# A change to a kernel

A Trainium2 kernel in raw Bass. Each change is traced through the code before it is run; then its result is given, and at the end why.

## The inputs

From the reference program:

~~~python
D_MODEL = 1024
BATCH = 1
SEQ = 1024
DEPTH = 1
HEAD_DIM = 64
ROPE_THETA = 10000.0
NORM_EPS = 1e-6
NEG_INF = -1e30
BIG = 1e4
NSA_HEADS = 8
NSA_KV_HEADS = 2
NSA_GROUP = NSA_HEADS // NSA_KV_HEADS
CMP_BLOCK = 32
CMP_STRIDE = 16
CMP_HIDDEN = 256
SLC_BLOCK = 64
SLC_TOPN = 8
SLC_LOCAL = 2
WINDOW = 512
NSA_QCHUNK = 64
DSA_HEADS = 8
IDX_HEADS = 4
IDX_DIM = 64
DSA_TOPK_MAX = 256
DSA_QCHUNK = 128
D_FF = -(-8 * D_MODEL // (3 * 256)) * 256
IN_SPLIT = (
    NSA_HEADS * HEAD_DIM,
    NSA_KV_HEADS * HEAD_DIM,
    NSA_KV_HEADS * HEAD_DIM,
    NSA_KV_HEADS * HEAD_DIM,
    NSA_KV_HEADS * HEAD_DIM,
    NSA_KV_HEADS * HEAD_DIM,
    NSA_KV_HEADS * HEAD_DIM,
    3 * NSA_HEADS,
    DSA_HEADS * HEAD_DIM,
    HEAD_DIM,
    HEAD_DIM,
    IDX_HEADS * IDX_DIM,
    IDX_DIM,
    IDX_HEADS,
    2 * D_MODEL,
)
D_IN = sum(IN_SPLIT)
kernel_name = 'hybrid_nsa_dsa_gated_block'
_drawn_inputs = setup_inputs
def setup_inputs(seed: int = 0) -> dict:
    key = jax.random.key(seed)
    ks = jax.random.split(key, 17)
    f32 = jnp.float32
    def w(k, shape, fan_in):
        return jax.random.normal(k, shape, f32) * fan_in ** -0.5
    def gain(k, shape):
        return 1.0 + 0.05 * jax.random.normal(k, shape, f32)
    return {
        'x': jax.random.normal(ks[0], (BATCH, SEQ, D_MODEL), f32),
        'norm_mix': gain(ks[1], (DEPTH, D_MODEL)),
        'w_in': w(ks[2], (DEPTH, D_MODEL, D_IN), D_MODEL),
        'cmp_pos_k': 0.1 * jax.random.normal(ks[3], (DEPTH, CMP_BLOCK, HEAD_DIM), f32),
        'cmp_w1_k': w(ks[4], (DEPTH, CMP_BLOCK * HEAD_DIM, CMP_HIDDEN), CMP_BLOCK * HEAD_DIM),
        'cmp_w2_k': w(ks[5], (DEPTH, CMP_HIDDEN, HEAD_DIM), CMP_HIDDEN),
        'cmp_pos_v': 0.1 * jax.random.normal(ks[6], (DEPTH, CMP_BLOCK, HEAD_DIM), f32),
        'cmp_w1_v': w(ks[7], (DEPTH, CMP_BLOCK * HEAD_DIM, CMP_HIDDEN), CMP_BLOCK * HEAD_DIM),
        'cmp_w2_v': w(ks[8], (DEPTH, CMP_HIDDEN, HEAD_DIM), CMP_HIDDEN),
        'w_branch_nsa': w(ks[9], (DEPTH, NSA_HEADS * HEAD_DIM, D_MODEL), NSA_HEADS * HEAD_DIM),
        'w_branch_dsa': w(ks[10], (DEPTH, DSA_HEADS * HEAD_DIM, D_MODEL), DSA_HEADS * HEAD_DIM),
        'w_out': w(ks[11], (DEPTH, D_MODEL, D_MODEL), D_MODEL),
        'norm_ffn': gain(ks[12], (DEPTH, D_MODEL)),
        'w_gate': w(ks[13], (DEPTH, D_MODEL, D_FF), D_MODEL),
        'w_up': w(ks[14], (DEPTH, D_MODEL, D_FF), D_MODEL),
        'w_down': w(ks[15], (DEPTH, D_FF, D_MODEL), D_FF),
        'norm_final': gain(ks[16], (D_MODEL,)),
    }
def setup_inputs(seed=0):
    import zlib
    import numpy as np
    out = dict(_drawn_inputs(seed))
    spreads = {}
    factors = {'norm_mix': 3.323, 'cmp_pos_k': 8.0, 'cmp_pos_v': 3.856, 'norm_ffn': 3.703}
    for name, (base, spread) in spreads.items():
        noise = np.random.default_rng([zlib.crc32(name.encode()), seed]).standard_normal(out[name].shape)
        drawn = base * np.exp(spread * noise) if base else spread * noise
        out[name] = __import__('jax').numpy.asarray(drawn.astype(out[name].dtype))
    for name, factor in factors.items():
        out[name] = (out[name] * factor).astype(out[name].dtype)
    return out
~~~

## The kernel

This version passes the check below. Parts that the changes do not touch are left out, as marked.

~~~python
from contextlib import ExitStack
import concourse.bass as bass
import numpy as np
from concourse import mybir
F32 = mybir.dt.float32
F32R = mybir.dt.float32r
BF16 = mybir.dt.bfloat16
I32 = mybir.dt.int32
ALU = mybir.AluOpType
ACT = mybir.ActivationFunctionType
X = mybir.AxisListType.X
P = 128
HD = 64
NEG = -1e30
BIG = 1e4
EPS = 1e-6
def nth(keys):
    return {k: n + 1 for n, k in enumerate(keys)}
def hybrid_block(nc, A, out, scratch):
    _, S, D = A["x"].shape
    FF = A["w_gate"].shape[2]
    NT, KT, FT = S // P, D // P, FF // P
    HALF, HT = S // 2, S // 2 // P
    H, KV, G = 8, 2, 4
    IH = 4
    TOPK = 256
    WIN = 512
    SLC, NSLC, TOPN = 64, S // 64, 8
    CSTR, CBLK = 16, 32
    NW = (S - CBLK) // CSTR + 1
    JP = CBLK // 2
    HH = A["cmp_w1_k"].shape[2] // P
    off = np.cumsum([0, 512, 128, 128, 128, 128, 128, 128, 24, 512, 64, 64, 256, 64, 4]).tolist()
    (_, o_kc, _, _, _, o_kwn, _, _, o_qb, o_kb, _, _, _, _, o_gm) = off
    IDX, QB, CMP, WKV, QA = "idx", "qb", "cmp", "win", "qa"
    ORDER = [IDX, QB, CMP, WKV, QA]
    COLS = {IDX: (o_kb, o_gm - o_kb), QB: (o_qb, 512), CMP: (o_kc, 512), WKV: (o_kwn, 280), QA: (0, 512)}
    ROPED = {IDX: [(0, 1), (128, 5)], QB: [(0, 8)], CMP: [(0, 2), (256, 2)], WKV: [(0, 2)], QA: [(0, 8)]}
    QBLK = {IDX: [(128, 4, 2)], QB: [(0, 8, 0)], CMP: [], WKV: [], QA: [(0, 8, 0)]}
    KBLK = {IDX: [(0, 0), (384, 6)], QB: [], CMP: [(256, 0), (320, 2)], WKV: [(0, 0), (64, 2)], QA: []}
    GROUPS = {IDX: [4, 4], QB: [4, 4], CMP: [4, 2], WKV: [4], QA: [4, 4]}
# ... lines 42 to 45 left out
    def sem(name):
        return ctx.enter_context(nc.semaphore(name))
    def sb(stack, name, shape, dt=F32):
        return stack.enter_context(nc.sbuf_tensor(name, shape, dt))
# ... lines 50 to 53 left out
    causal = sb(mix, "causal_bias", [P, S], BF16)
# ... lines 55 to 61 left out
    TK = list(range(TOPK // P, NT))
# ... lines 63 to 72 left out
    def score_of(i):
        return score[:, sc_at[i]:sc_at[i] + P * (i + 1)]
# ... lines 75 to 77 left out
    RAW, RING = 2, 4
    def ring_memory(stack, tag):
        return ([sb(stack, f"{tag}_raw{n}", [P, 1024]) for n in range(RAW)],
                [sb(stack, f"{tag}_hi{n}", [P, 1024], F32R) for n in range(RING)],
                [sb(stack, f"{tag}_lo{n}", [P, 1024], F32R) for n in range(RING)])
# ... lines 83 to 90 left out
    with ExitStack() as s:
        XR = 4
# ... lines 93 to 123 left out
    s_sb = [sb(work, f"s{n}", [P, S]) for n in range(2)]
    PR = 3
    p_sb = [sb(work, f"p{n}", [P, S]) for n in range(PR)]
    pT = [sb(work, f"pT{n}", [P, NT, P]) for n in range(2)]
    slcb = sb(work, "slc_bias", [P, KV, S])
# ... lines 129 to 131 left out
    c_p = sb(work, "c_p", [P, H, 64])
    c_pT = sb(work, "c_pT", [P, 4, P])
    c_st = sb(work, "c_st", [P, 4, H])
    pg = sb(work, "p_group", [P, KV, 68])
    bs = sb(work, "blk_score", [P, KV, NSLC])
    rk = sb(work, "rank", [P, KV, NSLC])
    cmp_a = sb(work, "cmp_above", [P, KV, NSLC, NSLC])
    cmp_b = sb(work, "cmp_equal", [P, KV, NSLC, NSLC])
    free_blk = sb(work, "blk_free", [P, NT, NSLC])
    set_blk = sb(work, "blk_set", [P, NT, NSLC])
    seen = sb(work, "row_sees_window", [P, 1])
    lower = sb(work, "lower_index", [P, NSLC, NSLC])
    nmax = sb(work, "nmax", [P, 3, NT, H])
    psum_p = sb(work, "psum_p", [P, 3, NT, H])
# ... lines 146 to 172 left out
    psA = ctx.enter_context(nc.psum_tensor("psA", [P, 4, 512], F32))
    psT = ctx.enter_context(nc.psum_tensor("psT", [P, 4, 512], F32))
    psA2 = psA[:].rearrange("p (a b) c -> p a (b c)", a=2)
    def chunk_items(src, first, width):
        return [[(src[:, 2 * n:2 * n + 2, first:first + width], 0, 2, width)] for n in range(KT // 2)]
    items1 = sum((chunk_items(w_in, *COLS[c]) for c in ORDER), [])
    NCH = len(items1)
# ... lines 180 to 194 left out
    Z_STEPS, G_STEPS = 8 * len(ORDER), 4 * KT
    free1 = [8 * (n // 4) + 7 if n < NCH else Z_STEPS + 2 * (n - NCH) + 1 for n in range(len(items1))]
    M_STEPS, O_STEPS, F_STEPS = 2 * KT, 2 * NT, FT
    free2 = [2 * j + 1 for j in range(KT)] + [M_STEPS + 8 * (n // 4) + 7 for n in range(8)]
    for t in range(2):
        at = M_STEPS + O_STEPS + 2 * F_STEPS * t
        free2 += [at + n // 2 for n in range(2 * FT)] + [at + FT + n for n in range(FT)]
    class Ring:
        def __init__(self, tag, items, free, raw, hi, lo):
            self.items, self.free, self.raw, self.hi, self.lo = items, free, raw, hi, lo
            self.gone = []
            self.raw_in = [sem(f"{tag}_raw_in{n}") for n in range(RAW)]
            self.hi_done, self.lo_done, self.freed = sem(f"{tag}_hi"), sem(f"{tag}_lo"), sem(f"{tag}_free")
            self.landed, total = [], [0] * RAW
            for n, parts in enumerate(items):
                total[n % RAW] += 16 * len(parts)
                self.landed.append(total[n % RAW])
        def due(self, step, depth):
            return [n for n in range(depth, len(self.items)) if self.free[n - depth] == step]
        def used(self, n):
            parts = self.items[n]
            return parts[-1][1] + parts[-1][2] * parts[-1][3]
        def load(self, sp, n):
            if n >= RAW:
                sp.wait_ge(self.lo_done, n - RAW + 1)
            for src, at, k, w in self.items[n]:
                dst = self.raw[n % RAW][:, at:at + k * w].rearrange("p (k w) -> p k w", k=k)
                sp.dma_start(dst, src).then_inc(self.raw_in[n % RAW], 16)
        def split_hi(self, act, n):
            act.wait_ge(self.raw_in[n % RAW], self.landed[n])
            if n >= RING:
                act.wait_ge(*self.gone[n - RING])
            u = self.used(n)
            nc.scalar.copy(self.hi[n % RING][:, 0:u], self.raw[n % RAW][:, 0:u]).then_inc(self.hi_done, 1)
        def split_lo(self, pool, n):
            pool.wait_ge(self.hi_done, n + 1)
            u = self.used(n)
            nc.gpsimd.tensor_tensor(self.lo[n % RING][:, 0:u], self.raw[n % RAW][:, 0:u],
                                    self.hi[n % RING][:, 0:u].bitcast(F32), ALU.subtract).then_inc(self.lo_done, 1)
        def parts(self, n, k):
            return tuple(x[n % RING][:, 0:self.used(n)].rearrange("p (k w) -> p k w", k=k)
                         for x in (self.hi, self.lo))
    w1 = Ring("w1", items1, free1, raw1, hi1, lo1)
    w2 = Ring("w2", items2, free2, raw2, hi2, lo2)
# ... lines 239 to 242 left out
    NA = 2 * NT
    LAST = len(zsteps) - 1
# ... lines 245 to 247 left out
        units += [("win", i, h) for h in range(H)] + [("slc", i, h) for h in range(H)]
    NU = len(units)
    units += [("dsa", i, h) for i in range(NT) for h in range(H)]
    BR = {"slc": 0, "win": 1, "dsa": 2}
    def keys_of(a, i):
        n = min(i + 1, WIN // P + 1) if a == "win" else i + 1
        return i + 1 - n, n
    def seg(n):
        return [(c, min(c + 512, n * P)) for c in range(0, n * P, 512)]
    T_LAG, V_LAG, F_LAG, Y_LAG = 2, 3, 4, 5
    STEPS6 = len(units) + Y_LAG + 1
    def at(u):
        return units[u] if 0 <= u < len(units) else (None, None, None)
    groups6, opened, taken = [], [], []
    for u in range(STEPS6):
        if u < NU and u % 16 == 0:
            opened.append(("cs", u // 16))
        if u < NU and u % 16 == 8:
            groups6.append(("cp", u // 16, 0))
# ... lines 267 to 277 left out
    g6 = {k: n for n, k in enumerate(groups6)}
    o6 = {k: n for n, k in enumerate(opened)}
    def by_act(key):
        return key[0] == "cp" or (key[0] == "p" and (key[1] + key[2]) % 2 == 0)
# ... lines 282 to 296 left out
    sq_done, var_done, sd_done, xs_done = sem("sq"), sem("var"), sem("sd"), sem("xs")
    xt_ps, xh_done, xl_done = sem("xt_ps"), sem("xh"), sem("xl")
    z_ps, z_out, rope_done = sem("z_ps"), sem("z_out"), sem("rope")
    bh_done, bl_done = sem("blk_hi"), sem("blk_lo")
    zt_ps, zt_out = sem("zt_ps"), sem("zt_out")
    spilled = [sem(f"spilled{n}") for n in range(2)]
    id_ps, relu_done, sc_done = sem("id_ps"), sem("relu"), sem("score_sum")
    g_ps, g_out = sem("g_ps"), sem("g_out")
    g_stored = [sem(f"g_stored{n}") for n in range(2)]
    dve_seq = sem("dve_seq")
    tk_done = sem("topk_bias")
    cw_in, cx_k, cx_v = sem("cw_in"), sem("cx_k"), sem("cx_v")
    ch_ps, ch_out, ck_ps, ck_hi, c_done = sem("ch_ps"), sem("ch_out"), sem("ck_ps"), sem("ck_hi"), sem("c_done")
    kT_in = sem("kT_in")
    q_in = [sem(f"q_in{n}") for n in range(2)]
    s_ps, s_done, p_done = sem("s_ps"), sem("s_done"), sem("p_done")
    t_ps, t_act, t_dve = sem("t_ps"), sem("t_act"), sem("t_dve")
    cs_ps, cs_out, ce_done, cp_done, sb_done = sem("cs_ps"), sem("cs_out"), sem("ce"), sem("cp"), sem("slc_bias_done")
    pv_ps, o_out, y_done, yh_done = sem("pv_ps"), sem("o_out"), sem("y_done"), sem("yh")
# ... lines 316 to 334 left out
    w2.gone = [(m_ps, 2 * j + 2) for j in range(KT)]
# ... lines 336 to 346 left out
    def tok(i):
        return slice(P * i, P * (i + 1))
    def heads(ap, n):
        return ap.rearrange("p (h d) -> p h d", h=n)
    N_CONST1 = 9
    N_CONST6 = N_CONST1 + 1 + 11
    def windows(eng, n, done):
        for g in range(KV):
            src = kcvcT[HD * g:HD * (g + 1), n, :].rearrange("p (c s) -> p s c", s=CSTR)
            for u in range(2):
                for j in range(2):
                    last = eng.tensor_tensor(
                        xc[n][HD * u:HD * (u + 1), 8 * j:8 * j + 8, g, 0:NW], src[:, u::2, j:j + NW],
                        posc[n][HD * g:HD * (g + 1), CSTR * j + u:CSTR * (j + 1):2].unsqueeze(2).to_broadcast([HD, 8, NW]),
                        ALU.add)
                    last.then_inc(done, 1)
    def evac_p(eng, copy, v, act_side):
        a, i, h = at(v)
        for g, (c0, c1) in enumerate(seg(keys_of(a, i)[1])):
            key = ("p", v, g)
            if by_act(key) != act_side:
                continue
            eng.wait_ge(t_ps, g6[key] + 1)
            if v >= 2:
                eng.wait_ge(pv_ps, v - 1)
            copy(pT[v % 2][:, c0 // P:c1 // P, :].rearrange("p k t -> p (k t)"), psT[:, g6[key] % 2, 0:c1 - c0])\
                .then_inc(t_act if act_side else t_dve, 1)
    @block.sync
    def _(sp):
        def load_x(i):
            if i >= XR:
                sp.wait_ge(xs_done, i - XR + 1)
            sp.dma_start(xr[i % XR][:], x_rows[i]).then_inc(x_in[i % XR], 16)
# ... lines 380 to 390 left out
        def spill(q):
            c, i = zsteps[q]
            if c == IDX:
                return
            sp.wait_ge(zt_out, turned[q, 0] if c in (CMP, WKV) else turned[q, 1])
            n = spills[q] - 1
            t = tq[n % 2]
            if c in (QA, QB):
                dst, src = qD["nsa" if c == QA else "dsa"][i], t[:].rearrange("p b t -> p (b t)")
            else:
                dst, src = kD["slc" if c == CMP else "win"][:, :, tok(i)], t[:, 0:4, :]
            sp.dma_start(dst, src.bitcast(F32)).then_inc(spilled[n % 2], 16)
# ... lines 403 to 433 left out
        for k in range(2 * NT):
            set_, i = ("nsa", k) if k < NT else ("dsa", k - NT)
            if k >= 2:
                sp.wait_ge(s_ps, 16 * (k - 1) if k <= NT + 1 else NU + 8 * (k - 1 - NT))
            sp.dma_start(qt[k % 2][:].rearrange("p h t -> p (h t)").bitcast(F32), qD[set_][i])\
                .then_inc(q_in[k % 2], 16)
        sp.wait_ge(pv_ps, len(units))
        sp.wait_ge(t_dve, len(dve_took))
        for n in range(RAW + RING):
            w2.load(sp, n)
        for m in range(M_STEPS):
            for n in w2.due(m, RAW + RING):
                w2.load(sp, n)
            if m >= 2:
                sp.wait_ge(m_done, m - 1)
            j, half = m // 2, m % 2
            for b in range(2):
                sp.dma_start(gl[m % 2][:, b, :], gD[KT * b + j, :, HALF * half:HALF * (half + 1)])\
                    .then_inc(gl_in[m % 2], 16)
        sp.wait_ge(m_done, M_STEPS)
        for o in range(O_STEPS):
            for n in w2.due(M_STEPS + o, RAW + RING):
                w2.load(sp, n)
            if o >= 2:
                sp.wait_ge(h_done, o - 1)
            n, i = o // NT, o % NT
            sp.dma_start(xl[o % 2], x_rows[i][:, 512 * n:512 * (n + 1)]).then_inc(xl_in[o % 2], 16)
        sp.wait_ge(h_done, O_STEPS)
        sp.dma_start(gain2[:], A["norm_ffn"][0:1, :].to_broadcast([P, D])).then_inc(gain_in, 16)
        for t in range(2):
            at_ = M_STEPS + O_STEPS + 2 * FT * t
            for f in range(FT):
                for n in w2.due(at_ + f, RAW + RING):
# ... lines 467 to 479 left out
    def _(pool):
        total = [0]
        def made(ins):
            ins.then_inc(consts, 1)
            total[0] += 1
            pool.wait_ge(consts, total[0])
        def select(ap, keep, fill, first, per_row, pattern):
            made(pool.affine_select(out=ap, in_=ap, compare_op=keep, fill=fill, base=first,
                                    pattern=pattern, channel_multiplier=per_row))
# ... lines 489 to 497 left out
        for n in range(len(items1)):
            w1.split_lo(pool, n)
        pool.wait_ge(cw_in, 16 * 10)
        pool.wait_ge(zt_out, len(turned))
        pool.wait_ge(z_out, Z_STEPS)
        made(pool.memset(xc[1][:, :, :, NW:64], 0.0))
        windows(nc.gpsimd, 1, cx_v)
        pool.wait_ge(c_done, 1)
        made(pool.memset(lower[:], 1.0))
        select(lower[:], ALU.is_gt, 0.0, 0, 0, [[1, NSLC], [-1, NSLC]])
        made(pool.memset(free_blk[:], 1.0))
        select(free_blk[:], ALU.is_ge, 0.0, -2 * SLC, 1, [[P, NT], [-SLC, NSLC]])
        made(pool.memset(free_blk[:, :, 0:1], 0.0))
        made(pool.memset(set_blk[:], BIG))
        select(set_blk[:], ALU.is_ge, NEG, 0, 1, [[P, NT], [-SLC, NSLC]])
        select(set_blk[:, :, 1:NSLC], ALU.is_gt, 0.0, 3 * SLC, -1, [[-P, NT], [SLC, NSLC - 1]])
        made(pool.memset(pg[:], 0.0))
        made(pool.memset(seen[:], 1.0))
        select(seen[:], ALU.is_ge, 0.0, 1 - CBLK, 1, [[0, 1]])
        for n in range(len(items2)):
            w2.split_lo(pool, n)
    @block.scalar
    def _(act):
        a_ = nc.scalar
        for b in range(2):
            for i in range(HT * b, HT * (b + 1)):
                act.wait_ge(x_in[i % XR], 16 * (i // XR + 1))
                if i >= 2:
                    act.wait_ge(sq_done, i - 1)
                a_.activation(blk[i % 2][:].rearrange("p b t -> p (b t)").bitcast(F32), xr[i % XR][:], ACT.Square,
                              accum_out=stat[:, 0, i:i + 1]).then_inc(sq_done, 1)
            act.wait_ge(var_done, b + 1)
            a_.activation(stat[:, 2, HT * b:HT * b + HT], stat[:, 1, HT * b:HT * b + HT], ACT.Sqrt).then_inc(sd_done, 1)
# ... lines 531 to 597 left out
        def stage2(first, stop):
            for q in range(first, stop + 2):
                if q < stop:
                    for n in w1.due(q, RING):
                        w1.split_hi(act, n)
                    z_evac(q)
                if first <= q - 1 < stop:
                    block_hi(q - 1)
                if first <= q - 2 < stop:
                    turned_out(q - 2)
        stage2(0, NT)
        for v, (i, h) in enumerate(iunits):
            act.wait_ge(id_ps, v + 1)
            ps = psA2[:, v % 2, 0:P * (i + 1)]
            a_.activation(ps, ps, ACT.Relu, scale=HD ** -0.5).then_inc(relu_done, 1)
        act.wait_ge(id_ps, len(iunits))
        stage2(NT, Z_STEPS)
# ... lines 615 to 625 left out
        for hh in range(HH):
            act.wait_ge(ch_ps, HH + hh + 1)
            for r in range(2):
                last = a_.activation(hid_v[:, hh, :, r, :], psA[:, HH + hh, 0:P].rearrange("p (g w) -> p g w", g=KV),
                                     ACT.Gelu_apprx_tanh)
            last.then_inc(ch_out, 1)
        act.wait_ge(ck_ps, 1)
        a_.copy(kcm[:, :, 0, :], psT[:, 0, 0:P].rearrange("p (g w) -> p g w", g=KV)).then_inc(ck_hi, 1)
        for u in range(STEPS6):
            if u < NU and u % 16 == 0:
                i = u // 16
                act.wait_ge(cs_out, i + 1)
                a_.activation(c_p[:], c_s[:], ACT.Exp, scale=HD ** -0.5).then_inc(ce_done, 1)
            a, i, h = at(u)
            if a:
                n = P * keys_of(a, i)[1]
                act.wait_ge(s_done, u + 1)
                if u >= PR:
                    b, j, _ = at(u - PR)
                    act.wait_ge(t_ps, g6["p", u - PR, len(seg(keys_of(b, j)[1])) - 1] + 1)
                a_.activation(p_sb[u % PR][:, 0:n], s_sb[u % 2][:, 0:n], ACT.Exp, scale=-1.0,
                              bias=nmax[:, BR[a], i, h:h + 1],
                              accum_out=psum_p[:, BR[a], i, h:h + 1]).then_inc(p_done, 1)
            if u < NU and u % 16 == 8:
                i = u // 16
                act.wait_ge(t_ps, g6["cp", i, 0] + 1)
                if i >= 1:
                    act.wait_ge(co_ps, i)
                a_.copy(c_pT[:].rearrange("p a t -> p (a t)"), psT[:, g6["cp", i, 0] % 2, :]).then_inc(t_act, 1)
            v = u - T_LAG
            a, i, h = at(v)
            if a:
                evac_p(act, a_.copy, v, True)
            a, i, h = at(u - Y_LAG)
            if a in ("slc", "dsa") and h == H - 1:
                key = ("y", a, i)
                act.wait_ge(t_ps, g6[key] + 1)
                a_.copy(yTh["dsa" if a == "dsa" else "nsa"][:, :, tok(i)],
                        psT[:, g6[key] % 2, :].rearrange("p (k t) -> p k t", k=4)).then_inc(yh_done, 1)
        for n in range(RING):
            w2.split_hi(act, n)
# ... lines 667 to 675 left out
        def norm_squares(r, t):
            for b in range(HT):
                if b >= 2:
                    act.wait_ge(hq_done, HT * r + b - 1)
                a_.activation(hn[b % 2][:], hrow[:, HT * t + b, :], ACT.Square, accum_out=hstat[:, r, 0, b:b + 1])\
                    .then_inc(hq_done, 1)
            act.wait_ge(hv_done, r + 1)
            a_.activation(hstat[:, r, 2, :], hstat[:, r, 1, :], ACT.Sqrt).then_inc(hd_done, 1)
        def turn_h(t):
            for n in range(8 * t, 8 * t + 8):
                b, g = n // 2 % HT, n % 2
                act.wait_ge(ht_ps, n + 1)
                if t and n == 8:
                    act.wait_ge(f_ps, FT)
                a_.copy(hTh[:, 4 * g:4 * g + 4, tok(b)], psT[:, n % 4, :].rearrange("p (k t) -> p k t", k=4))\
                    .then_inc(hh_done, 1)
        def act_hi(fc):
            act.wait_ge(af_done, fc + 1)
            if fc >= FT:
                act.wait_ge(d_ps, 8)
            a_.copy(aTh[:, fc % FT, :], af[fc % 2][:]).then_inc(ah_done, 1)
        act.wait_ge(h_done, O_STEPS)
        norm_squares(0, 0)
        turn_h(0)
# ... lines 700 to 727 left out
    def _(pe):
        def three(ps, pairs, start=True, stop=True):
            for n, ((ah, al), (bh, bl)) in enumerate(pairs):
                first, last = start and n == 0, stop and n == len(pairs) - 1
                pe.matmul(ps, ah, bh, start=first, stop=False)
                pe.matmul(ps, ah, bl, start=False, stop=False)
                mm = pe.matmul(ps, al, bh, start=False, stop=last)
            return mm
        def turn4(bank, blocks):
            for n, src in enumerate(blocks):
                mm = pe.transpose(bank[:, P * n:P * (n + 1)], src, ident[:])
            return mm
# ... lines 740 to 766 left out
        def z_turn(q):
            c, i = zsteps[q]
            pe.wait_ge(bl_done, q + 1)
            for g, n in enumerate(GROUPS[c]):
                k = turned[q, g]
                if k > 4:
                    pe.wait_ge(zt_out, k - 4)
                src = [blk[q % 2][:, 4 * g + b, :].bitcast(F32) for b in range(n)]
                if c == CMP and g == 1:
                    src = [kcvc[q % 2][:, P * b:P * (b + 1)] for b in range(2)]
                turn4(psT[:, (NA + k - 1) % 4, :], src).then_inc(zt_ps, 1)
        def stage2(first, stop):
            for q in range(first, stop + 2):
                if q < stop:
                    z_step(q)
                if first <= q - 2 < stop:
                    z_turn(q - 2)
        def scores(ps, q_, k_hi, k_lo, n):
            for c0, c1 in seg(n):
                pe.matmul(ps[:, c0:c1], q_, k_hi[:, c0:c1], start=True, stop=False)
                mm = pe.matmul(ps[:, c0:c1], q_, k_lo[:, c0:c1], start=False, stop=True)
            return mm
# ... lines 789 to 827 left out
        pe.wait_ge(c_done, 1)
        def group(key):
            n = g6[key]
            if n >= 2:
                before = groups6[n - 2]
                pe.wait_ge(*((t_act, act_took[before]) if by_act(before) else (t_dve, dve_took[before])))
            return psT[:, n % 2, :]
        def accumulator(key):
            n = o6[key]
            if n >= 2:
                pe.wait_ge(o_out, o_took[opened[n - 2]])
            return psT[:, 2 + n % 2, :]
        for u in range(STEPS6):
# ... lines 841 to 849 left out
            if u < NU and u % 16 == 8:
                i = u // 16
                pe.wait_ge(cp_done, i + 1)
                turn4(group(("cp", i, 0)), [c_p[:, 2 * n:2 * n + 2, :].rearrange("p a w -> p (a w)") for n in range(4)])\
                    .then_inc(t_ps, 1)
            if u < NU and u % 16 == 9:
                i = u // 16
                pe.wait_ge(t_act, act_took["cp", i, 0])
                bank = accumulator(("co", i))
                for n in range(4):
                    mm = pe.matmul(bank[:, P * n:P * (n + 1)], c_pT[:, n, :], vbd[:, 2 * n // G, :], start=True, stop=True)
                mm.then_inc(co_ps, 1)
            a, i, h = at(u)
            if a:
                if u == 0:
                    pe.wait_ge(kT_in, 32)
                if u >= 2:
                    pe.wait_ge(s_done, u - 1)
                k0, n = keys_of(a, i)
                cols = slice(P * k0, P * (k0 + n))
                if a == "dsa":
                    k = NT + i
                    pe.wait_ge(q_in[k % 2], 16 * (k // 2 + 1))
                    mm = scores(psA2[:, u % 2, :], qt[k % 2][:, h, :], kbT[:, 0, cols], kbT[:, 1, cols], n)
                else:
                    kk = kT[a]
                    mm = scores(psA2[:, u % 2, :], qt[i % 2][:, h, :], kk[:, h // G, 0, cols], kk[:, h // G, 1, cols], n)
                mm.then_inc(s_ps, 1)
            v = u - T_LAG
            a, i, h = at(v)
            if a:
                pe.wait_ge(p_done, v + 1)
                for g, (c0, c1) in enumerate(seg(keys_of(a, i)[1])):
                    turn4(group(("p", v, g)), [p_sb[v % PR][:, c:c + P] for c in range(c0, c1, P)]).then_inc(t_ps, 1)
            v = u - V_LAG
            a, i, h = at(v)
            if a:
                k0, n = keys_of(a, i)
                for g in range(len(seg(n))):
                    key = ("p", v, g)
                    pe.wait_ge(*((t_act, act_took[key]) if by_act(key) else (t_dve, dve_took[key])))
                bank = accumulator((a, i)) if h == 0 else psT[:, 2 + o6[a, i] % 2, :]
                for k in range(n):
# ... lines 893 to 899 left out
            if a in ("slc", "dsa") and h == H - 1:
                key = ("y", a, i)
                pe.wait_ge(*((y_done, i + 1) if a == "slc" else (o_out, o_took[key[1:]])))
                y = ya[(ysteps[key] - 1) % 2]
                turn4(group(key), [y[:, P * k:P * (k + 1)] for k in range(4)]).then_inc(t_ps, 1)
        pe.wait_ge(t_dve, len(dve_took))
        pe.wait_ge(s_done, len(units))
        for m in range(M_STEPS):
            j, half = m // 2, slice(HALF * (m % 2), HALF * (m % 2 + 1))
# ... lines 909 to 916 left out
            mm.then_inc(m_ps, 1)
        pe.wait_ge(ml_done, M_STEPS)
        pe.wait_ge(m_done, M_STEPS)
        for o in range(O_STEPS):
            n, i = o // NT, o % NT
# ... lines 922 to 933 left out
        def turn_h(t):
            for n in range(8 * t, 8 * t + 8):
                b, g = n // 2, n % 2
                pe.wait_ge(hn_done, b + 1)
                if n >= 4:
                    pe.wait_ge(hl_done, n - 3)
                turn4(psT[:, n % 4, :], [hn[b % 2][:, P * k:P * (k + 1)] for k in range(4 * g, 4 * g + 4)])\
                    .then_inc(ht_ps, 1)
# ... lines 942 to 984 left out
    def _(dve):
        v_ = nc.vector
        seq = [0]
        def signal(ins):
            ins.then_inc(dve_seq, 1)
            seq[0] += 1
            return seq[0]
        def then(ins):
            ins.then_inc(dve_seq, 1)
            seq[0] += 1
            dve.wait_ge(dve_seq, seq[0])
        def rstd(st, c):
            then(v_.reciprocal(st[:, 3, c], st[:, 2, c]))
            then(v_.tensor_tensor(st[:, 4, c], st[:, 3, c], st[:, 3, c], ALU.mult))
            then(v_.tensor_tensor(st[:, 4, c], st[:, 4, c], st[:, 1, c], ALU.mult))
            then(v_.tensor_scalar(st[:, 4, c], st[:, 4, c], -0.5, 1.5, ALU.mult, ALU.add))
            then(v_.tensor_tensor(st[:, 3, c], st[:, 3, c], st[:, 4, c], ALU.mult))
        def x_lo(i):
            for n in (2 * i, 2 * i + 1):
                g = n % 2
                dve.wait_ge(xh_done, n + 1)
                v_.tensor_tensor(xTl[:, 4 * g:4 * g + 4, tok(i)], psT[:, n % 4, :].rearrange("p (k t) -> p k t", k=4),
                                 xTh[:, 4 * g:4 * g + 4, tok(i)].bitcast(F32), ALU.subtract).then_inc(xl_done, 1)
# ... lines 1008 to 1037 left out
            def out_of(col, w):
                return (kcvc[q % 2] if c == CMP and col == 0 else r)[:, col:col + w]
# ... lines 1040 to 1079 left out
        NTK = len(TK)
        R = slice(0, NTK)
        def counts(threshold):
            done = []
            for n, i in enumerate(TK):
                if n >= 2:
                    dve.wait_ge(dve_seq, done[n - 2])
                done.append(signal(v_.tensor_scalar((tk_gt, tk_eq)[n % 2][:, 0:P * (i + 1)], score_of(i), threshold(n),
                                                    None, ALU.is_ge, ALU.add, accum_out=count[:, n:n + 1])))
            dve.wait_ge(dve_seq, done[-1])
        def bisect_start():
            dve.wait_ge(sc_done, len(iunits))
            counts(lambda n: 0.0)
            v_.memset(bit_cur[:], 0)
            then(v_.tensor_scalar(bit_flip[:, R], count[:, R], float(TOPK), -1.0, ALU.is_lt, ALU.mult))
        def bisect(bit):
            then(v_.tensor_scalar(bit_try[:, R], bit_cur[:, R], 1 << bit, None, ALU.bitwise_or))
            then(v_.tensor_tensor(bit_try[:, R], bit_try[:, R], bit_flip[:, R], ALU.bitwise_xor))
            counts(lambda n: bit_try[:, n:n + 1].bitcast(F32))
            then(v_.tensor_scalar(bit_keep[:, R], count[:, R], float(TOPK), float(1 << bit), ALU.is_ge, ALU.mult))
            then(v_.tensor_tensor(bit_cur[:, R], bit_cur[:, R], bit_keep[:, R], ALU.bitwise_or))
# ... lines 1101 to 1134 left out
        v_.tensor_tensor(kcm[:, :, 1, :], psT[:, 0, 0:P].rearrange("p (g w) -> p g w", g=KV),
                         kcm[:, :, 0, :].bitcast(F32), ALU.subtract)
        dve.wait_ge(ck_ps, 1 + KV)
        for g in range(KV):
            for r in range(2):
# ... lines 1140 to 1142 left out
        def cmp_scores(i):
            n = o6["cs", i]
            dve.wait_ge(cs_ps, i + 1)
            if i == 0:
                dve.wait_ge(consts, N_CONST6)
            v_.tensor_tensor(c_s[:], heads(psT[:, 2 + n % 2, :], H),
                             cmpb[:, i, :].unsqueeze(1).to_broadcast([P, H, 64]), ALU.add).then_inc(o_out, 1)
            dve.wait_ge(o_out, o_took["cs", i])
            then(v_.tensor_reduce(c_st[:, 0, :], c_s[:], X, ALU.max))
            v_.tensor_tensor(c_s[:], c_s[:], c_st[:, 0, :].unsqueeze(2).to_broadcast([P, H, 64]), ALU.subtract)\
                .then_inc(cs_out, 1)
        def cmp_probs(i):
            dve.wait_ge(ce_done, i + 1)
            then(v_.tensor_reduce(c_st[:, 1, :], c_p[:], X, ALU.add))
            then(v_.reciprocal(c_st[:, 2, :], c_st[:, 1, :]))
            if i == 0:
                then(v_.tensor_scalar(c_st[:, 2, :], c_st[:, 2, :], seen[:, 0:1], None, ALU.mult))
            v_.tensor_tensor(c_p[:], c_p[:], c_st[:, 2, :].unsqueeze(2).to_broadcast([P, H, 64]), ALU.mult)\
                .then_inc(cp_done, 1)
        def block_bias(i):
            n, w = 2 * (i + 1), P * (i + 1)
            dve.wait_ge(cp_done, i + 1)
            then(v_.tensor_reduce(pg[:, :, 1:65], c_p[:].rearrange("p (a g) w -> p a w g", a=KV), X, ALU.add))
            then(v_.tensor_tensor(bs[:], pg[:, :, 0:64:4], pg[:, :, 1:65:4], ALU.add))
            for k in (2, 3, 4):
                then(v_.tensor_tensor(bs[:], bs[:], pg[:, :, k:k + 64:4], ALU.add))
            then(v_.tensor_tensor(bs[:], bs[:], free_blk[:, i, :].unsqueeze(1).to_broadcast([P, KV, NSLC]), ALU.mult))
            then(v_.tensor_tensor(bs[:], bs[:], set_blk[:, i, :].unsqueeze(1).to_broadcast([P, KV, NSLC]), ALU.add))
            for a in range(KV):
                other = bs[:, a, :].unsqueeze(1).to_broadcast([P, NSLC, NSLC])
                own = bs[:, a, :].unsqueeze(2).to_broadcast([P, NSLC, NSLC])
                v_.tensor_tensor(cmp_a[:, a], other, own, ALU.is_gt)
                last = v_.tensor_tensor(cmp_b[:, a], other, own, ALU.is_equal)
            then(last)
            for a in range(KV):
                last = v_.tensor_tensor(cmp_b[:, a], cmp_b[:, a], lower[:], ALU.mult)
            then(last)
            then(v_.tensor_tensor(cmp_a[:], cmp_a[:], cmp_b[:], ALU.add))
            then(v_.tensor_reduce(rk[:], cmp_a[:], X, ALU.add))
            then(v_.tensor_scalar(rk[:], rk[:], TOPN - 0.5, NEG, ALU.is_gt, ALU.mult))
            for a in range(KV):
                last = v_.tensor_copy(slcb[:, a, 0:w].rearrange("p (j s) -> p j s", s=SLC),
                                      rk[:, a, 0:n].unsqueeze(2).to_broadcast([P, n, SLC]))
            then(last)
            for a in range(KV):
                last = v_.tensor_tensor(slcb[:, a, w - P:w], slcb[:, a, w - P:w], causal[:, S - P:S], ALU.add)
            last.then_inc(sb_done, 1)
        def unit_scores(u):
            a, i, h = at(u)
            w = P * keys_of(a, i)[1]
            if a == "win":
                bias = winb[:, WIN + P - w:WIN + P]
            elif a == "slc" and 2 * (i + 1) > TOPN:
                bias = slcb[:, h // G, 0:w]
                dve.wait_ge(sb_done, i - TOPN // 2 + 1)
            elif a == "dsa" and i in sc_at:
                bias = score_of(i)
            else:
                bias = causal[:, S - w:S]
            dve.wait_ge(s_ps, u + 1)
            if u >= 2:
                dve.wait_ge(p_done, u - 1)
            v_.tensor_tensor_reduce(out=s_sb[u % 2][:, 0:w], in0=psA2[:, u % 2, 0:w], in1=bias, scale=-(HD ** -0.5),
                                    scalar=3e38, op0=ALU.add, op1=ALU.min,
                                    accum_out=nmax[:, BR[a], i, h:h + 1]).then_inc(s_done, 1)
        def finish(a, i):
            ps = heads(psT[:, 2 + o6[a, i] % 2, :], H)
# ... lines 1210 to 1214 left out
            if a == "dsa":
                if ysteps[key] > 2:
                    dve.wait_ge(t_ps, g6[groups_y[ysteps[key] - 3]] + 1)
                v_.tensor_tensor(heads(y[:], H), ps, r.unsqueeze(2).to_broadcast([P, H, HD]), ALU.mult).then_inc(o_out, 1)
                return
            branch = 1 if a == "slc" else 2
            then(v_.tensor_tensor(r, r, nsa_gate[:, i, H * branch:H * (branch + 1)], ALU.mult))
            v_.tensor_tensor(heads(yt[:], H), ps, r.unsqueeze(2).to_broadcast([P, H, HD]), ALU.mult).then_inc(o_out, 1)
            dve.wait_ge(o_out, o_took[a, i])
            add = v_.tensor_tensor(y[:], y[:], yt[:], ALU.add)
            if a == "slc":
                add.then_inc(y_done, 1)
            else:
                then(add)
        groups_y = list(ysteps)
        for u in range(STEPS6):
            if u < NU and u % 16 == 0:
                cmp_scores(u // 16)
            if at(u)[0]:
                unit_scores(u)
            if u < NU and u % 16 == 1:
                cmp_probs(u // 16)
                if 2 * (u // 16 + 1) > TOPN:
                    block_bias(u // 16)
            if at(u - T_LAG)[0]:
                evac_p(dve, v_.tensor_copy, u - T_LAG, False)
            if u < NU and u % 16 == 10:
                i = u // 16
                key = ("y", "slc", i)
                dve.wait_ge(co_ps, i + 1)
                if ysteps[key] > 2:
                    dve.wait_ge(t_ps, g6[groups_y[ysteps[key] - 3]] + 1)
                v_.tensor_tensor(heads(ya[(ysteps[key] - 1) % 2][:], H), heads(psT[:, 2 + o6["co", i] % 2, :], H),
                                 nsa_gate[:, i, 0:H].unsqueeze(2).to_broadcast([P, H, HD]), ALU.mult).then_inc(o_out, 1)
                dve.wait_ge(o_out, o_took["co", i])
            a, i, h = at(u - F_LAG)
# ... lines 1251 to 1259 left out
        def merged_lo(m):
            j, half = m // 2, slice(HALF * (m % 2), HALF * (m % 2 + 1))
            dve.wait_ge(mh_done, m + 1)
            v_.tensor_tensor(mTl[:, j, half], mf[m % 2][:], mTh[:, j, half].bitcast(F32), ALU.subtract).then_inc(ml_done, 1)
        for m in range(M_STEPS):
# ... lines 1265 to 1270 left out
            if m >= 2:
                dve.wait_ge(mh_done, m - 1)
                dve.wait_ge(ml_done, m - 1)
            v_.tensor_tensor(mf[m % 2][:], ma[:], mb[:], ALU.add).then_inc(m_done, 1)
            if m >= 1:
                merged_lo(m - 1)
        merged_lo(M_STEPS - 1)
        for o in range(O_STEPS):
            n, i = o // NT, o % NT
            dve.wait_ge(o_ps, o + 1)
            dve.wait_ge(xl_in[o % 2], 16 * (o // 2 + 1))
            v_.tensor_tensor(hrow[:, i, 512 * n:512 * (n + 1)], psA[:, o % 4, :], xl[o % 2], ALU.add).then_inc(h_done, 1)
        def norm(r, t):
            dve.wait_ge(hq_done, HT * (r + 1))
            v_.tensor_scalar(hstat[:, r, 1, :], hstat[:, r, 0, :], 1.0 / D, EPS, ALU.mult, ALU.add).then_inc(hv_done, 1)
            dve.wait_ge(hv_done, r + 1)
            dve.wait_ge(hd_done, r + 1)
            rstd(hstat[:, r], slice(0, HT))
            dve.wait_ge(gain_in, 16 * min(r + 2, 3) if r != 1 else 32)
            for b in range(HT):
                i = HT * t + b
                if r < 2:
                    if b >= 2:
                        dve.wait_ge(ht_ps, 8 * t + 2 * (b - 1))
                    v_.scalar_tensor_tensor(out=hn[b % 2][:], in0=hrow[:, i, :], scalar=hstat[:, r, 3, b:b + 1], in1=gain2[:],
                                            op0=ALU.mult, op1=ALU.mult).then_inc(hn_done, 1)
                    if b >= 1:
                        h_lo(t, b - 1)
# ... lines 1299 to 1303 left out
        def h_lo(t, b):
            for g in range(2):
                n = 8 * t + 2 * b + g
                dve.wait_ge(hh_done, n + 1)
                v_.tensor_tensor(hTl[:, 4 * g:4 * g + 4, tok(b)], psT[:, n % 4, :].rearrange("p (k t) -> p k t", k=4),
                                 hTh[:, 4 * g:4 * g + 4, tok(b)].bitcast(F32), ALU.subtract).then_inc(hl_done, 1)
        def act_lo(fc):
            dve.wait_ge(ah_done, fc + 1)
            v_.tensor_tensor(aTl[:, fc % FT, :], af[fc % 2][:], aTh[:, fc % FT, :].bitcast(F32), ALU.subtract)\
                .then_inc(al_done, 1)
# ... lines 1314 to 1335 left out
INS = ["x", "norm_mix", "w_in", "cmp_pos_k", "cmp_w1_k", "cmp_w2_k", "cmp_pos_v", "cmp_w1_v", "cmp_w2_v",
       "w_branch_nsa", "w_branch_dsa", "w_out", "norm_ffn", "w_gate", "w_up", "w_down", "norm_final"]
def rope_tables(seq):
    half = HD // 2
    freq = (10000.0 ** (-np.arange(half, dtype=np.float64) / half)).astype(np.float32)
    angle = np.arange(seq, dtype=np.float32)[:, None] * freq[None, :]
    cos, sin = np.cos(angle), np.sin(angle)
    return np.concatenate([cos, cos], 1), np.concatenate([-sin, sin], 1)
def kernel(**inputs):
# ... lines 1345 to 1348 left out
    seq, d = arrays["x"].shape[1:]
    arrays["rope_cos"], arrays["rope_sin"] = rope_tables(seq)
    feeds = {f"in_{name}_dram": a for name, a in arrays.items()}
    A = {name: nc.dram_tensor(f"in_{name}_dram", a.shape, F32, kind="ExternalInput").ap() for name, a in arrays.items()}
    out = nc.dram_tensor("out_dram", (1, seq, d), F32, kind="ExternalOutput").ap()
    nt = seq // P
    scratch = {name: nc.dram_tensor(f"scratch_{name}", shape, F32, kind="Internal").ap() for name, shape in {
# ... lines 1356 to 1361 left out
~~~

## The check

Each version is built for the chip and then run in the instruction-level simulator with its race detector on. The run must end, and the outputs must be finite and agree with the reference within bounds. A version can fail by a data race, a semaphore race, a deadlock, NaN or inf, wrong values, a read of memory that it has not written, or a refusal by the build. The simulator fills memory that was never written with NaN and refuses most reads of bytes that still belong to an earlier tile. The race detector takes semaphore waits and drains, with what follows from them, as order. Queue order serves between TensorE's matmuls and transposes, except in the row-tile case below; on another engine it does not order a compute instruction's write after an earlier compute instruction's read, whatever the distance. It also counts as data races, when nothing orders them, two engines on one PSUM bank and 32-partition quadrant, reads included; two matmuls from different row tiles of one tiling mode into one bank and quadrant; and two Pool instructions in which different Q7 cores both read or both write the same 16 partitions, the cores being counted from each operand's start partition. A wait on an engine's compute instruction covers its earlier compute instructions. Most reads of SBUF or PSUM bytes last written under another tensor's name are refused, padding included.

## Change 1, to the kernel above

~~~diff
--- before.py
+++ after.py
@@ -254,7 +254,7 @@
         return i + 1 - n, n
     def seg(n):
         return [(c, min(c + 512, n * P)) for c in range(0, n * P, 512)]
-    T_LAG, V_LAG, F_LAG, Y_LAG = 2, 3, 4, 5
+    E_LAG, T_LAG, V_LAG, F_LAG, Y_LAG = 1, 2, 3, 4, 5
     STEPS6 = len(units) + Y_LAG + 1
     def at(u):
         return units[u] if 0 <= u < len(units) else (None, None, None)
@@ -303,7 +303,8 @@
     id_ps, relu_done, sc_done = sem("id_ps"), sem("relu"), sem("score_sum")
     g_ps, g_out = sem("g_ps"), sem("g_out")
     g_stored = [sem(f"g_stored{n}") for n in range(2)]
-    dve_seq = sem("dve_seq")
+    bs_done, rank_done = sem("blk_score_done"), sem("rank_done")
+    dve_seq, pool_seq = sem("dve_seq"), sem("pool_seq")
     tk_done = sem("topk_bias")
     cw_in, cx_k, cx_v = sem("cw_in"), sem("cx_k"), sem("cx_v")
     ch_ps, ch_out, ck_ps, ck_hi, c_done = sem("ch_ps"), sem("ch_out"), sem("ck_ps"), sem("ck_hi"), sem("c_done")
@@ -442,7 +443,7 @@
         for n in range(RAW + RING):
             w2.load(sp, n)
         for m in range(M_STEPS):
-            for n in w2.due(m, RAW + RING):
+            for n in w2.due(m - 2, RAW + RING):
                 w2.load(sp, n)
             if m >= 2:
                 sp.wait_ge(m_done, m - 1)
@@ -451,9 +452,11 @@
                 sp.dma_start(gl[m % 2][:, b, :], gD[KT * b + j, :, HALF * half:HALF * (half + 1)])\
                     .then_inc(gl_in[m % 2], 16)
         sp.wait_ge(m_done, M_STEPS)
-        for o in range(O_STEPS):
-            for n in w2.due(M_STEPS + o, RAW + RING):
+        for o in range(O_STEPS + 2):
+            for n in w2.due(M_STEPS + o - 2, RAW + RING):
                 w2.load(sp, n)
+            if o >= O_STEPS:
+                continue
             if o >= 2:
                 sp.wait_ge(h_done, o - 1)
             n, i = o // NT, o % NT
@@ -514,6 +517,35 @@
         made(pool.memset(pg[:], 0.0))
         made(pool.memset(seen[:], 1.0))
         select(seen[:], ALU.is_ge, 0.0, 1 - CBLK, 1, [[0, 1]])
+        seq = [0]
+        def then(ins):
+            ins.then_inc(pool_seq, 1)
+            seq[0] += 1
+            pool.wait_ge(pool_seq, seq[0])
+        def block_bias(i):
+            n, w = 2 * (i + 1), P * (i + 1)
+            pool.wait_ge(cp_done, i + 1)
+            head = c_p[:].rearrange("p (a g) w -> p g a w", a=KV)
+            then(nc.gpsimd.tensor_tensor(pg[:, :, 1:65], head[:, 0], head[:, 1], ALU.add))
+            for g in range(2, G):
+                then(nc.gpsimd.tensor_tensor(pg[:, :, 1:65], pg[:, :, 1:65], head[:, g], ALU.add))
+            then(nc.gpsimd.tensor_tensor(bs[:], pg[:, :, 0:64:4], pg[:, :, 1:65:4], ALU.add))
+            for k in (2, 3, 4):
+                then(nc.gpsimd.tensor_tensor(bs[:], bs[:], pg[:, :, k:k + 64:4], ALU.add))
+            then(nc.gpsimd.tensor_tensor(bs[:], bs[:], free_blk[:, i, :].unsqueeze(1).to_broadcast([P, KV, NSLC]), ALU.mult))
+            nc.gpsimd.tensor_tensor(bs[:], bs[:], set_blk[:, i, :].unsqueeze(1).to_broadcast([P, KV, NSLC]), ALU.add)\
+                .then_inc(bs_done, 1)
+            pool.wait_ge(rank_done, i - TOPN // 2 + 1)
+            pool.wait_ge(s_done, 16 * i)
+            for a in range(KV):
+                last = nc.gpsimd.tensor_copy(slcb[:, a, 0:w].rearrange("p (j s) -> p j s", s=SLC),
+                                      rk[:, a, 0:n].unsqueeze(2).to_broadcast([P, n, SLC]))
+            then(last)
+            for a in range(KV):
+                last = nc.gpsimd.tensor_tensor(slcb[:, a, w - P:w], slcb[:, a, w - P:w], causal[:, S - P:S], ALU.add)
+            last.then_inc(sb_done, 1)
+        for i in range(TOPN // 2, NT):
+            block_bias(i)
         for n in range(len(items2)):
             w2.split_lo(pool, n)
     @block.scalar
@@ -632,20 +664,23 @@
         act.wait_ge(ck_ps, 1)
         a_.copy(kcm[:, :, 0, :], psT[:, 0, 0:P].rearrange("p (g w) -> p g w", g=KV)).then_inc(ck_hi, 1)
         for u in range(STEPS6):
+            v = u - E_LAG
+            a, i, h = at(v)
+            if a:
+                n = P * keys_of(a, i)[1]
+                act.wait_ge(s_done, v + 1)
+                if v >= PR:
+                    b, j, _ = at(v - PR)
+                    act.wait_ge(t_ps, g6["p", v - PR, len(seg(keys_of(b, j)[1])) - 1] + 1)
+                a_.activation(p_sb[v % PR][:, 0:n], s_sb[v % 2][:, 0:n], ACT.Exp, scale=-1.0,
+                              bias=nmax[:, BR[a], i, h:h + 1],
+                              accum_out=psum_p[:, BR[a], i, h:h + 1]).then_inc(p_done, 1)
             if u < NU and u % 16 == 0:
                 i = u // 16
                 act.wait_ge(cs_out, i + 1)
+                if i > TOPN // 2:
+                    act.wait_ge(sb_done, i - TOPN // 2)
                 a_.activation(c_p[:], c_s[:], ACT.Exp, scale=HD ** -0.5).then_inc(ce_done, 1)
-            a, i, h = at(u)
-            if a:
-                n = P * keys_of(a, i)[1]
-                act.wait_ge(s_done, u + 1)
-                if u >= PR:
-                    b, j, _ = at(u - PR)
-                    act.wait_ge(t_ps, g6["p", u - PR, len(seg(keys_of(b, j)[1])) - 1] + 1)
-                a_.activation(p_sb[u % PR][:, 0:n], s_sb[u % 2][:, 0:n], ACT.Exp, scale=-1.0,
-                              bias=nmax[:, BR[a], i, h:h + 1],
-                              accum_out=psum_p[:, BR[a], i, h:h + 1]).then_inc(p_done, 1)
             if u < NU and u % 16 == 8:
                 i = u // 16
                 act.wait_ge(t_ps, g6["cp", i, 0] + 1)
@@ -859,6 +894,12 @@
                 for n in range(4):
                     mm = pe.matmul(bank[:, P * n:P * (n + 1)], c_pT[:, n, :], vbd[:, 2 * n // G, :], start=True, stop=True)
                 mm.then_inc(co_ps, 1)
+            v = u - T_LAG
+            a, i, h = at(v)
+            if a:
+                pe.wait_ge(p_done, v + 1)
+                for g, (c0, c1) in enumerate(seg(keys_of(a, i)[1])):
+                    turn4(group(("p", v, g)), [p_sb[v % PR][:, c:c + P] for c in range(c0, c1, P)]).then_inc(t_ps, 1)
             a, i, h = at(u)
             if a:
                 if u == 0:
@@ -875,12 +916,6 @@
                     kk = kT[a]
                     mm = scores(psA2[:, u % 2, :], qt[i % 2][:, h, :], kk[:, h // G, 0, cols], kk[:, h // G, 1, cols], n)
                 mm.then_inc(s_ps, 1)
-            v = u - T_LAG
-            a, i, h = at(v)
-            if a:
-                pe.wait_ge(p_done, v + 1)
-                for g, (c0, c1) in enumerate(seg(keys_of(a, i)[1])):
-                    turn4(group(("p", v, g)), [p_sb[v % PR][:, c:c + P] for c in range(c0, c1, P)]).then_inc(t_ps, 1)
             v = u - V_LAG
             a, i, h = at(v)
             if a:
@@ -1159,15 +1194,8 @@
                 then(v_.tensor_scalar(c_st[:, 2, :], c_st[:, 2, :], seen[:, 0:1], None, ALU.mult))
             v_.tensor_tensor(c_p[:], c_p[:], c_st[:, 2, :].unsqueeze(2).to_broadcast([P, H, 64]), ALU.mult)\
                 .then_inc(cp_done, 1)
-        def block_bias(i):
-            n, w = 2 * (i + 1), P * (i + 1)
-            dve.wait_ge(cp_done, i + 1)
-            then(v_.tensor_reduce(pg[:, :, 1:65], c_p[:].rearrange("p (a g) w -> p a w g", a=KV), X, ALU.add))
-            then(v_.tensor_tensor(bs[:], pg[:, :, 0:64:4], pg[:, :, 1:65:4], ALU.add))
-            for k in (2, 3, 4):
-                then(v_.tensor_tensor(bs[:], bs[:], pg[:, :, k:k + 64:4], ALU.add))
-            then(v_.tensor_tensor(bs[:], bs[:], free_blk[:, i, :].unsqueeze(1).to_broadcast([P, KV, NSLC]), ALU.mult))
-            then(v_.tensor_tensor(bs[:], bs[:], set_blk[:, i, :].unsqueeze(1).to_broadcast([P, KV, NSLC]), ALU.add))
+        def block_ranks(i):
+            dve.wait_ge(bs_done, i - TOPN // 2 + 1)
             for a in range(KV):
                 other = bs[:, a, :].unsqueeze(1).to_broadcast([P, NSLC, NSLC])
                 own = bs[:, a, :].unsqueeze(2).to_broadcast([P, NSLC, NSLC])
@@ -1179,14 +1207,7 @@
             then(last)
             then(v_.tensor_tensor(cmp_a[:], cmp_a[:], cmp_b[:], ALU.add))
             then(v_.tensor_reduce(rk[:], cmp_a[:], X, ALU.add))
-            then(v_.tensor_scalar(rk[:], rk[:], TOPN - 0.5, NEG, ALU.is_gt, ALU.mult))
-            for a in range(KV):
-                last = v_.tensor_copy(slcb[:, a, 0:w].rearrange("p (j s) -> p j s", s=SLC),
-                                      rk[:, a, 0:n].unsqueeze(2).to_broadcast([P, n, SLC]))
-            then(last)
-            for a in range(KV):
-                last = v_.tensor_tensor(slcb[:, a, w - P:w], slcb[:, a, w - P:w], causal[:, S - P:S], ALU.add)
-            last.then_inc(sb_done, 1)
+            v_.tensor_scalar(rk[:], rk[:], TOPN - 0.5, NEG, ALU.is_gt, ALU.mult).then_inc(rank_done, 1)
         def unit_scores(u):
             a, i, h = at(u)
             w = P * keys_of(a, i)[1]
@@ -1228,16 +1249,16 @@
                 then(add)
         groups_y = list(ysteps)
         for u in range(STEPS6):
+            if at(u - T_LAG)[0]:
+                evac_p(dve, v_.tensor_copy, u - T_LAG, False)
             if u < NU and u % 16 == 0:
                 cmp_scores(u // 16)
             if at(u)[0]:
                 unit_scores(u)
             if u < NU and u % 16 == 1:
                 cmp_probs(u // 16)
-                if 2 * (u // 16 + 1) > TOPN:
-                    block_bias(u // 16)
-            if at(u - T_LAG)[0]:
-                evac_p(dve, v_.tensor_copy, u - T_LAG, False)
+            if u < NU and u % 16 == 4 and u // 16 >= TOPN // 2:
+                block_ranks(u // 16)
             if u < NU and u % 16 == 10:
                 i = u // 16
                 key = ("y", "slc", i)
~~~

### Trace

1. Diff in order.
- `E_LAG = 1` is added.
- Semaphores `bs_done`, `rank_done` and `pool_seq` are added.
- SP: both `w2.due` arguments shift by -2, and the O loop gets two extra trips.
- Pool: `block_bias(i)` for i = 4..7 writes `pg`, `bs`, `slcb` and reads `c_p`, `rk`, `causal`, `free_blk`, `set_blk`.
- ACT: exp runs for unit u-1, placed before the `c_p` exp. The `c_p` exp gains a `sb_done` wait.
- PE: the transposes of unit u-2 move before the scores of unit u.
- DVE: `block_bias` shrinks to `block_ranks` at u%16 == 4, and `evac_p` moves to the head of the step.

2. SP coverage. The depth is 6 and `free2` starts 1,3,..,15, then 23 four times, then 31 four times. Item 6 was due at m=1 and is now issued at m=3. Item 12 (free 13) comes at m=15. Item 13 (free 15) comes at o=1. Items 14..17 (free 23) come at o=9, and items 18..21 (free 31) at o=17, which `range(O_STEPS + 2)` reaches. The arguments run -2..13 and then 14..31 without a gap, and the FFN loop starts at 32. Every item loads once, in order.

3. Can a late load starve its user? If ACT splits by `due(step, RING)` (those lines are left out), item k up to 11 is split at step 2k-7 and loaded at m = 2k-9, two steps ahead. Items 14 and 15 are split at step 23 (o=7) but load at o=9. By then SP has passed only `h_done` >= 7, which needs PE output steps 0..6. Those use items 8..11, all loaded. Load 14 waits `lo_done` 13, so hi of item 12, whose release is the eighth output step; that step's `xl` was issued at o=7. At o=17 item 18 waits lo of item 16, whose release is the sixteenth output step; `xl` for it was issued at o=15. No cycle. `load` still waits on lo of n-2, which follows the hi read, so each raw slot is free and its semaphore has no two loads in flight.

4. Pool operands. `head[:, 0]` is [P, 2, 64], the same as `pg[:, :, 1:65]`. The last strided read `4:68:4` ends at column 64, and `pg` was memset over all 68 columns. The constant count is 11 after `c_done`, and `N_CONST6` = 21 still holds, since the new operations use `pool_seq`. All operands are in SBUF and start at partition 0, so core k stays on its own 16 partitions. The Trainium skill says GpSimd cannot touch PSUM; none of these does. `tensor_reduce` is replaced by `tensor_tensor`. The skill says add-reduce folds from the first element; the chain h0+h1+h2+h3 has that order.

5. `c_p` hazards. Pool reads it after `cp_done` i+1, which follows the DVE multiply. The next writer is the ACT exp at u=16(i+1). For i=5 it waits `sb_done` 1, which is `block_bias(4)` finished; for i=7 it waits 3, `block_bias(6)`. For i=4 no Pool reader exists yet. The PE read is closed by ACT's own wait on `t_ps` at u%16 == 8. Does the DVE write race? It waits `ce_done`, behind that exp. Closed.

6. `bs` and `rk`. `bs_done` is 1 at i=4, and `block_ranks(4)` waits 4-4+1 = 1. DVE reads `bs`, writes `rk` and raises `rank_done` to 1. Pool waits 1 before copying from `rk`, and its next `bs` write follows that wait, so the DVE reads are over. The next DVE `rk` write is at u=84, after the unit at u=72 waited `sb_done` 1, which covers the Pool copies. At i=7 all three counts are 4.

7. `slcb`. Its readers are slc units 16i+8..16i+15. Pool waits `s_done` 16i before overwriting: for i=5 that is 80, all units 0..79, including the slc readers of i=4. The first read of i waits `sb_done` i-3. The copies for a=0 and a=1 are disjoint; `then(last)` precedes the adds, and the signal on the last add covers the earlier one. `w` at i=4 is 640, and only 0:640 is read. The full `rk` is written, so nothing unwritten is met. `causal` is built outside the printed lines; DVE also reads it behind the constants wait, and whether Pool makes it cannot be seen in the left-out lines. Its name and place at the head, among Pool's `select` constants, fit Pool's `made` waits, and at i=4 Pool stands behind `cp_done` 5 and `s_done` 64, so DVE has long passed its consts wait.

8. Cycle Pool/DVE/ACT at i=4. DVE u=65 raises `cp_done` 5, Pool raises `bs_done` 1, DVE u=68 ranks, Pool needs `s_done` 64 (already reached) and raises `sb_done` 1, DVE u=72 proceeds. At u=80 ACT waits `sb_done` 1, already met. No loop.

9. ACT lag. At step u exp(u-1) waits `s_done` u, DVE's step u-1. DVE unit u waits `p_done` u-1, the exp of unit u-2, issued at ACT step u-1. PE transposes u-2 need the same count. With `PR` = 3, exp(u-1) waits the transposes of u-4, done at PE step u-2. The last unit's exp falls at u = len(units), inside `STEPS6`. `p_done` stays in unit order.

10. DVE head evacuation. `evac_p(u-2)` needs `t_ps` from PE step u and `pv_ps` u-3, the product of unit u-4 at PE step u-1. Does PE need anything DVE issues later in step u? The transposes need the second-previous group. Between ordinary units that is step u-1 or earlier. At u%16 == 8 with two segments, p(6,1) follows `cp` by two; ACT copies `cp` after exp(7), whose `s_done` is already due. The old order had transposes behind the scores; now PE transposes first, matching DVE's new head. At u=16i the accumulator for `cs` waits `co` of i-1, taken at DVE step 10. At 16i+3 `win` waits the slc finish at the same DVE step, which needs scores u, issued before PV. Closed.

11. Do banks or counts change? Group order remains cp, p, y; accumulator order is cs, win, co, slc; ACT evacuates cp, p, y; DVE's `o_out` order is unchanged. So the took tables still fit. `psA2[:, u % 2]` is still guarded by `s_done` u-1, and banks 0/1 of `psT` by `t_act` or `t_dve`.

12. Reuse of work memory. Pool's last read of `c_p`, `rk` and `causal` precedes `sb_done` 4, which DVE waits on before unit 120; SP's `pv_ps` wait follows that. `z_evac`, `selection` and `finish` are partly left out, but nothing printed changes them.

13. Weighing: no fault was found. The riskiest new access is Pool's read of `c_p` beside ACT's next exp, closed by `act.wait_ge(sb_done, i - TOPN // 2)`. The `slcb` overwrite is closed by `pool.wait_ge(s_done, 16 * i)`. The residual doubt is in the unseen ACT split lines and the `causal` setup. The forecast is a pass.

Verdict before the run: it passes the check (chance of passing: 88 in 100).

### Result

The version passed the check.

## Why change 1 passed

A near version deadlocked:

~~~text
DeadlockException: Deadlock detected!
simulate(): machine quiescent with 50 timeline(s) still parked — deadlock:
  core 0 I-10869: parked on SemWait { wait: SyncWait { sync_type: semaphore, id: 184, ant_name: Some("hn_done"), wait_mode: sem_ge_imm, wait_value: Some(1), wait_reg: None }, receive_overhead_ns: 29 }
[cut]
~~~

From that version to this one:

~~~diff
--- before.py
+++ after.py
@@ -456,6 +456,6 @@
             for n in w2.due(M_STEPS + o - 2, RAW + RING):
                 w2.load(sp, n)
-            if o == O_STEPS:
-                break
+            if o >= O_STEPS:
+                continue
             if o >= 2:
                 sp.wait_ge(h_done, o - 1)
~~~

The fragile spot is the late weight loading on SP. `w2.due(M_STEPS + o - 2, RAW + RING)` asks for each due step of this loop two trips late, so the last ones need extra trips. `M_STEPS` and `O_STEPS` are both 16. `free2` holds 31 for items 12..15, and with depth 6 that makes items 18..21 due at argument 31. That argument occurs only at o=17. `range(O_STEPS + 2)` reaches it, and `if o >= O_STEPS: continue` skips only the `xl` work while both extra trips run their loads. The FFN loop starts at 32 and never asks for 31.

The near version used `if o == O_STEPS: break`. At o=16 it asked for argument 30, which loads nothing, then left before 31. Items 18..21 were never loaded. With `due(step, RING)`, ACT would split item 18 at step 31 and wait on its `raw_in` before `norm_squares(0, 0)`; those ACT lines are left out, so this chain is likely, not shown. DVE's `norm` then lacks `hq_done`, and PE's `turn_h` parks on `hn_done` >= 1, which is the printed message.

The lateness is safe too: the load of 18 waits `lo_done` 17, and item 16 needs only the sixteenth output step, whose `xl` was issued at o=15. For the work moved to Pool, `act.wait_ge(sb_done, i - TOPN // 2)` guards `c_p` and `pool.wait_ge(s_done, 16 * i)` guards `slcb`. The deciding rule comes from the code: each item must be issued exactly once, and its load must close no cycle with its waiter.

On a chip. No chip run of this version is shown, and a pass in the simulator leaves that open.

The trace in hindsight. The forecast was right. Step 2 decided it: it placed items 18..21 at o=17, the very trip the near version lost, and step 3 showed the late loads close no cycle. Step 3 rested on left-out ACT split lines, marked with an "If". Step 7 rested partly on a guess about who builds `causal`. The result settles both doubts for the simulator: the split schedule did not hang, and Pool's read of `causal` raised no race.

To carry over. When a prefetch schedule is delayed by some steps, list the due arguments over the loop boundary and check that the extra trips reach the last one; a skip of the other work in those trips must not leave the loop.
